# A change to a kernel

A Trainium2 kernel in Tile. Each change is traced through the code before it is run; then its result is given, and at the end why.

## The inputs

From the reference program:

~~~python
D_MODEL = 1024
BATCH = 1
SEQ = 512
DEPTH = 1
MEM_LEN = 256
EPS = 1e-6
CONV_WIDTH = 4
SSD_EXPAND = 2
SSD_WIDTH = SSD_EXPAND * D_MODEL
SSD_HEAD_DIM = 64
SSD_HEADS = SSD_WIDTH // SSD_HEAD_DIM
SSD_GROUPS = 4
SSD_STATE = 128
SSD_CHUNK = 128
SSD_CONV_CH = SSD_WIDTH + 2 * SSD_GROUPS * SSD_STATE
LRU_WIDTH = 3 * D_MODEL // 2
LRU_BLOCKS = 16
LRU_BLOCK = LRU_WIDTH // LRU_BLOCKS
LRU_C = 8.0
MEM_HEADS = 4
MEM_HEAD_DIM = D_MODEL // MEM_HEADS
N_BRANCH = 3
SPLIT_POINTS = (
    SSD_WIDTH,
    SSD_WIDTH + SSD_CONV_CH,
    SSD_WIDTH + SSD_CONV_CH + SSD_HEADS,
    SSD_WIDTH + SSD_CONV_CH + SSD_HEADS + LRU_WIDTH,
    SSD_WIDTH + SSD_CONV_CH + SSD_HEADS + 2 * LRU_WIDTH,
    SSD_WIDTH + SSD_CONV_CH + SSD_HEADS + 2 * LRU_WIDTH + D_MODEL,
)
IN_WIDTH = SSD_WIDTH + SSD_CONV_CH + SSD_HEADS + 2 * LRU_WIDTH + D_MODEL + N_BRANCH * D_MODEL
kernel_name = "hybrid_ssd_rglru_memxattn_gated_block"
_first_inputs = setup_inputs
~~~

The reference program's inputs, by name, type and shape:

~~~text
x: float32 [1, 512, 1024]
mem: float32 [1, 256, 1024]
norm_g: float32 [1, 1024]
w_in: float32 [1, 1024, 12320]
ssd_conv_w: float32 [1, 4, 3072]
ssd_conv_b: float32 [1, 3072]
ssd_dt_bias: float32 [1, 32]
ssd_a_log: float32 [1, 32]
ssd_d: float32 [1, 32]
ssd_norm_g: float32 [1, 4, 512]
lru_conv_w: float32 [1, 4, 1536]
lru_conv_b: float32 [1, 1536]
lru_w_a: float32 [1, 16, 96, 96]
lru_b_a: float32 [1, 16, 96]
lru_w_x: float32 [1, 16, 96, 96]
lru_b_x: float32 [1, 16, 96]
lru_lambda: float32 [1, 1536]
mem_norm_g: float32 [1, 1024]
w_kv: float32 [1, 1024, 2048]
w_br_ssd: float32 [1, 2048, 1024]
w_br_lru: float32 [1, 1536, 1024]
w_br_mem: float32 [1, 1024, 1024]
w_out: float32 [1, 1024, 1024]
final_g: float32 [1024]
~~~

## The kernel

This version passes the check below. Parts that the changes do not touch are left out, as marked.

~~~python
from contextlib import ExitStack, nullcontext
import concourse.bass as bass
import concourse.tile as tile
from concourse import mybir
from concourse._compat import with_exitstack
F32 = mybir.dt.float32
F32R = mybir.dt.float32r
BF16 = mybir.dt.bfloat16
AF = mybir.ActivationFunctionType
ALU = mybir.AluOpType
AX = mybir.AxisListType
PSUM = bass.MemoryType.PSUM
DRAM = bass.MemoryType.DRAM
P = 128
S = 512
D = 1024
KD = D // P
NCH = S // P
EPS = 1e-6
GROUPS = 4
HPG = 8
GCH = 512
MEM = 256
BLK = 96
OFF_Z = 0
OFF_XS = 2048
OFF_B = 4096
OFF_C = 4608
OFF_DT = 5120
OFF_LG = 5152
OFF_LX = 6688
OFF_Q = 8224
OFF_G = 9248
class WeightStream:
    def __init__(self, nc, raw_pool, w_pool, ahead, raw_ahead, lo_engines):
# ... lines 36 to 40 left out
        self.lo_engines = lo_engines
        self.raws = []
        self.subs = []
        self.raw_tiles = {}
        self.pairs = {}
        self.lo_now = None
        self.lo_of = {}
        self.n_raw = 0
        self.behind = nullcontext
        self.n_sub = 0
        self.n_used = 0
    def add_cols(self, src, c0, n):
        if n == 0:
            return
        width = P * n
        r = len(self.raws)
        self.raws.append((src[:, c0:c0 + width].rearrange("(k p) c -> p k c", p=P), KD, width))
        for s in range(n):
            self.lo_of[len(self.subs)] = self.lo_now
            self.subs.append((r, KD, P, slice(0, KD), slice(s * P, (s + 1) * P)))
    def add_rows(self, src, r0, rows, c0):
        k = rows // P
        r = len(self.raws)
        self.raws.append((src[r0:r0 + rows, c0:c0 + 512].rearrange("(k p) c -> p k c", p=P), k, 512))
        for s in range(k // 2):
            self.subs.append((r, 2, 512, slice(2 * s, 2 * s + 2), slice(0, 512)))
    def add_branch(self, src, r0, rows, c0):
        k = rows // P
        r = len(self.raws)
        self.raws.append((src[r0:r0 + rows, c0:c0 + 512].rearrange("(k p) c -> p k c", p=P), k, 512))
        for s in range(2):
            self.lo_of[len(self.subs)] = self.lo_now
            self.subs.append((r, k, 256, slice(0, k), slice(s * 256, (s + 1) * 256)))
    def _load(self, upto):
        while self.n_raw <= min(upto, len(self.raws) - 1):
            src, k, w = self.raws[self.n_raw]
            t = self.raw_pool.tile([P, k * w], F32, tag="raw", name=f"raw{self.n_raw}")
            v = t.rearrange("p (k c) -> p k c", k=k)
            self.nc.sync.dma_start(v, src)
            self.raw_tiles[self.n_raw] = v
            self.n_raw += 1
    def advance(self, upto):
        while self.n_sub <= min(upto, len(self.subs) - 1):
            i = self.n_sub
            r, k, w, ks, cs = self.subs[i]
            self._load(r + self.raw_ahead)
            src = self.raw_tiles[r][:, ks, cs]
            hi = self.w_pool.tile([P, k * w], F32R, tag="whi", name=f"whi{i}").rearrange("p (k c) -> p k c", k=k)
            lo = self.w_pool.tile([P, k * w], F32R, tag="wlo", name=f"wlo{i}").rearrange("p (k c) -> p k c", k=k)
            with self.behind() if i < 4 else nullcontext():
                self.nc.scalar.copy(hi, src)
            lo_engine = self.lo_of.get(i) or self.lo_engines[i % len(self.lo_engines)]
            lo_engine.tensor_sub(lo, src, hi)
            self.pairs[i] = (hi, lo)
            self.n_sub += 1
    def next(self):
        i = self.n_used
        self.n_used += 1
        self.advance(i + self.ahead)
        return self.pairs.pop(i)
class Order:
    def __init__(self):
        self.items = []
        self.t = 0.0
    def at(self, key, fn):
        self.items.append((key, len(self.items), fn))
    def pe(self, length, fn):
        self.at(self.t, fn)
        self.t += length
        return self.t
    def emit(self):
        for _, _, fn in sorted(self.items, key=lambda it: it[:2]):
            fn()
def spread(a_units, b_steps, part=1.0):
    na, nb = len(a_units), len(b_steps)
    done = 0
    for i, u in enumerate(a_units):
        u()
        want = min(nb, int((i + 1) * nb / (na * part) + 1e-6))
        while done < want:
            b_steps[done]()
            done += 1
    while done < nb:
        b_steps[done]()
        done += 1
# ... lines 126 to 133 left out
):
    nc = tc.nc
    x2, mem2, out2 = x[0], mem[0], out[0]
    w_in2, w_kv2 = w_in[0], w_kv[0]
    w_ssd2, w_lru2, w_mem2, w_out2 = w_br_ssd[0], w_br_lru[0], w_br_mem[0], w_out[0]
    cp = ctx.enter_context(tc.tile_pool(name="consts", bufs=1))
    hp = ctx.enter_context(tc.tile_pool(name="hT", bufs=1))
    rawp = ctx.enter_context(tc.tile_pool(name="rawp", bufs=2))
    wp = ctx.enter_context(tc.tile_pool(name="wp", bufs=3))
    accp = ctx.enter_context(tc.tile_pool(name="accp", bufs=1))
    ssd_ctx = ctx.enter_context(ExitStack())
    sc = ssd_ctx.enter_context(tc.tile_pool(name="ssdc", bufs=1))
    pp = ctx.enter_context(tc.tile_pool(name="pp", bufs=1, space=PSUM))
    dp = ctx.enter_context(tc.tile_pool(name="dp", bufs=1, space=DRAM))
    V, A, G, T = nc.vector, nc.scalar, nc.gpsimd, nc.tensor
    def ps(tag, bufs=1):
        ps.n += 1
        return pp.tile([P, 512], F32, tag=tag, name=f"{tag}{ps.n}", bufs=bufs)
    ps.n = 0
    ws = WeightStream(nc, rawp, wp, 2, 1, [G, G, V])
    ident = cp.tile([P, P], F32, name="ident")
    tri = sc.tile([P, P], F32, name="tri")
    sel = sc.tile([P, P], F32, name="sel")
# ... lines 157 to 162 left out
    ones = sc.tile([1, P], F32, name="ones")
    G.memset(ones, 1.0)
    hTh = hp.tile([P, KD, S], F32R, tag="hTh", name="hTh")
    hTl = hp.tile([P, KD, S], F32R, tag="hTl", name="hTl")
    def split(hi, lo, src, lo_engine):
        first = A.copy(hi, src)
        lo_engine.tensor_sub(lo, src, hi)
        return first
    def norm_setup(pool, g_row, tagp):
        gb = pool.tile([P, D], F32, tag="gb", name=f"{tagp}gb")
        nc.sync.dma_start(gb, g_row.partition_broadcast(P))
        return [gb[:, 0:512], gb[:, 512:1024]]
    def norm_load(pool, src2, c, tagp, bufs):
        xt = pool.tile([P, D], F32, tag="xt", name=f"{tagp}x{c}", bufs=bufs)
        nc.sync.dma_start(xt, src2[c * P:(c + 1) * P, :])
        return xt
    def norm_chunk(pool, xt, gb, c, dst_h, dst_l, tagp, tags, meanwhile=None):
        junk = pool.tile([P, D], BF16, tag="junk", name=f"{tagp}j{c}")
        st = pool.tile([P, 3], F32, tag="st", name=f"{tagp}st{c}", bufs=4)
        A.activation(junk, xt, AF.Square, accum_out=st[:, 0:1])
# ... lines 183 to 189 left out
        for kk in range(2):
            pt = ps(tags[kk % len(tags)])
            for j in range(4):
                k = kk * 4 + j
# ... lines 194 to 199 left out
    mhalf = cp.tile([P, 1], F32, name="mhalf")
    G.memset(mhalf, -0.5)
    par1 = sc.tile([P, 120], F32, name="par1")
    par2 = cp.tile([P, 72], F32, name="par2")
    parb = cp.tile([BLK, 32], F32, name="parb")
    nparb = cp.tile([BLK, 16], F32, name="nparb")
    dbc = sc.tile([P, 32], F32, name="dbc")
    nega = sc.tile([P, 32], F32, name="nega")
    dtb = sc.tile([P, 32], F32, name="dtb")
    cvec = cp.tile([P, 12], F32, name="cvec")
    cneg = cp.tile([P, 12], F32, name="cneg")
    acs = sc.tile([P, P], F32, name="acs")
    dtq = sc.tile([P, P], F32, name="dtq")
    dec = sc.tile([P, P], F32, name="dec")
    cdb = sc.tile([P, P], F32, name="cdb")
    ea = sc.tile([P, P], F32, name="ea")
    acs_d = dp.tile([P, P], F32, name="acs_d")
    def softplus(pool, dst, src, n, tagp):
        ax = pool.tile([P, n], F32, tag="sp1", name=f"{tagp}1")
        V.scalar_tensor_tensor(ax, src, -1.0, src, op0=ALU.mult, op1=ALU.max)
        e = pool.tile([P, n], F32, tag="sp2", name=f"{tagp}2")
        A.activation(e, ax, AF.Exp, scale=-1.0)
        r = pool.tile([P, n], F32, tag="sp3", name=f"{tagp}3")
        V.tensor_scalar_add(ax, e, 2.0)
        V.reciprocal(r, ax)
        z = pool.tile([P, n], F32, tag="sp4", name=f"{tagp}4")
        V.tensor_mul(z, e, r)
        w = pool.tile([P, n], F32, tag="sp5", name=f"{tagp}5")
# ... lines 228 to 231 left out
        V.scalar_tensor_tensor(r, r, 1.0, z, op0=ALU.add, op1=ALU.mult)
        V.tensor_scalar_max(e, src, 0.0)
        V.scalar_tensor_tensor(dst, r, 2.0, e, op0=ALU.mult, op1=ALU.add)
    def mm3(dst, pairs):
        n = len(pairs)
        for i, (lh, ll, rh, rl) in enumerate(pairs):
            T.matmul(dst, lhsT=lh, rhs=rh, start=(i == 0), stop=False)
            T.matmul(dst, lhsT=lh, rhs=rl, start=False, stop=False)
            T.matmul(dst, lhsT=ll, rhs=rh, start=False, stop=(i == n - 1))
    def proj(tag="pj", bufs=4):
        hi, lo = ws.next()
        pt = ps(tag, bufs)
        mm3(pt, [(hi[:, k, :], lo[:, k, :], hTh[:, k, :], hTl[:, k, :]) for k in range(KD)])
        return pt
    def rows_proj(lhs, nchunk, nk):
        pts = [ps("pj", 4) for _ in range(nchunk)]
        for kk in range(nk // 2):
            hi, lo = ws.next()
            for k2 in range(2):
                k = 2 * kk + k2
                lh, ll = lhs(k)
                for c in range(nchunk):
                    sl = slice(c * P, (c + 1) * P)
                    first, last = k == 0, k == nk - 1
                    T.matmul(pts[c], lhsT=lh[:, sl], rhs=hi[:, k2, :], start=first, stop=False)
# ... lines 257 to 259 left out
    def conv(acc, pt, wcol, bcol):
        A.activation(acc, pt, AF.Identity, scale=wcol(3), bias=bcol)
        for t in (2, 1, 0):
            k = 3 - t
            V.scalar_tensor_tensor(acc[:, k:S], pt[:, 0:S - k], wcol(t), acc[:, k:S],
                                   op0=ALU.mult, op1=ALU.add)
    def silu2(dst, src, pool, name):
        t = pool.tile([P, S], F32, tag="sil", name=name, bufs=2)
        A.activation(t, src, AF.Tanh, scale=0.5)
        V.scalar_tensor_tensor(dst, t, 1.0, src, op0=ALU.add, op1=ALU.mult)
    merged = accp.tile([P, KD, S], F32, name="merged")
    def spec_group(g, branch=None):
        ws.add_cols(w_in2, OFF_B + g * P, 1)
        ws.add_cols(w_in2, OFF_C + g * P, 1)
        ws.add_cols(w_in2, OFF_XS + g * GCH, 2)
        if branch is not None:
            spec_branch(w_ssd2, branch * GCH, GCH)
        ws.add_cols(w_in2, OFF_XS + g * GCH + 256, 2)
        if g > 0:
            for r in range(2):
                ws.add_rows(w_in2, r * 512, 512, OFF_Z + g * GCH)
    def spec_branch(w, r0, rows):
        for i in range(2):
            ws.add_branch(w, r0, rows, i * 512)
    def spec_gate(b, i0=0, i1=4):
        for i in range(i0, i1):
            ws.add_cols(w_in2, OFF_G + b * D + i * 256, 2)
    def spec_lru(off, u):
        ws.add_cols(w_in2, off + u * 384, 2)
        ws.add_cols(w_in2, off + u * 384 + 256, 1)
    spec_group(0)
    for g in range(GROUPS - 1):
        spec_group(g + 1, g - 1 if g > 0 else None)
    spec_gate(0, 0, 2)
    spec_branch(w_ssd2, 2 * GCH, GCH)
    spec_gate(0, 2, 4)
    ws.add_cols(w_in2, OFF_LX, 2)
    spec_branch(w_ssd2, 3 * GCH, GCH)
    ws.add_cols(w_in2, OFF_LX + 256, 1)
    for u in range(4):
        if u == 0:
            ws.lo_now = V
            spec_gate(1, 0, 2)
        else:
            ws.lo_now = G
            spec_branch(w_lru2, (u - 1) * 384, 384)
        ws.lo_now = V
        spec_lru(OFF_LG, u)
        if u < 3:
            spec_lru(OFF_LX, u + 1)
    spec_gate(1, 2, 4)
    ws.lo_now = G
    spec_branch(w_lru2, 3 * 384, 384)
    ws.lo_now = None
    for i in range(4):
        ws.add_cols(w_in2, OFF_Q + i * 256, 2)
    for i in range(2):
        for j in range(2):
            ws.add_cols(w_kv2, (2 * i + j) * 256, 2)
        for r in range(2):
            ws.add_rows(w_kv2, r * 512, 512, D + i * 512)
    spec_gate(2)
    for i in range(4):
        ws.add_cols(w_mem2, i * 256, 2)
    for r in range(2):
        ws.add_rows(w_out2, r * 512, 512, 0)
    with tc.tile_pool(name="dtc", bufs=1, side="right") as p1, \
            tc.tile_pool(name="ph0", bufs=1, reuse_waits="tile") as p0:
        xts, zw = [], []
        xts.append(norm_load(p0, x2, 0, "h", 4))
        grow = p0.tile([1, D], F32, name="grow")
        nc.scalar.dma_start(grow, norm_g[0].rearrange("(o d) -> o d", o=1))
# ... lines 332 to 335 left out
        for r in range(4):
            zr = p0.tile([P, 2, 512], F32, tag="zr", name=f"zr{r}", bufs=4)
            nc.sync.dma_start(zr, w_in2[r * 256:(r + 1) * 256, OFF_Z:OFF_Z + 512].rearrange("(k p) c -> p k c", p=P))
            zw.append(zr)
            if r < 3:
                xts.append(norm_load(p0, x2, r + 1, "h", 4))
        zhl = []
        def z0_split(r):
            zh = p0.tile([P, 2, 512], F32R, tag="zh", name=f"zh{r}", bufs=4)
            zl = p0.tile([P, 2, 512], F32R, tag="zl", name=f"zl{r}", bufs=4)
            split(zh, zl, zw[r], G)
            zhl.append((zh, zl))
        def z0_mm(c, r):
            zh, zl = zhl[r]
            sl = slice(c * P, (c + 1) * P)
            for k2 in range(2):
                k = 2 * r + k2
                T.matmul(zps[c], lhsT=hTh[:, k, sl], rhs=zh[:, k2, :], start=(k == 0), stop=False)
                T.matmul(zps[c], lhsT=hTh[:, k, sl], rhs=zl[:, k2, :], start=False, stop=False)
                T.matmul(zps[c], lhsT=hTl[:, k, sl], rhs=zh[:, k2, :], start=False, stop=(k == KD - 1))
        ordered = {mybir.EngineType.PE, mybir.EngineType.DVE, mybir.EngineType.Activation, mybir.EngineType.Pool}
        with tc.manual_schedule(engines=ordered):
            for c in range(NCH):
# ... lines 359 to 361 left out
                for r in range(c + 1):
                    z0_mm(c, r)
        ws.behind = lambda: tc.issue_after(last.ins)
        rest = ctx.enter_context(ExitStack())
        rest.enter_context(ws.behind())
        for c in range(NCH):
            silu2(merged[:, 4 + c, :], zps[c], p0, f"slz0_{c}")
        wdt = p1.tile([P, KD, 32], F32, name="wdt")
        nc.sync.dma_start(wdt, w_in2[:, OFF_DT:OFF_DT + 32].rearrange("(k p) c -> p k c", p=P))
        raw1 = p1.tile([120, P], F32, name="raw1")
        nc.sync.dma_start(raw1[0:96], ssd_conv_w[0].rearrange("t (j p) -> (t j) p", p=P))
        nc.sync.dma_start(raw1[96:120], ssd_conv_b[0].rearrange("(j p) -> j p", p=P))
        raw2 = p1.tile([72, P], F32, name="raw2")
        nc.sync.dma_start(raw2[0:48], lru_conv_w[0].rearrange("t (j p) -> (t j) p", p=P))
        nc.sync.dma_start(raw2[48:60], lru_conv_b[0].rearrange("(j p) -> j p", p=P))
        nc.sync.dma_start(raw2[60:72], lru_lambda[0].rearrange("(j p) -> j p", p=P))
        raw3 = p1.tile([32, BLK], F32, name="raw3")
        nc.sync.dma_start(raw3[0:16], lru_b_a[0])
        nc.sync.dma_start(raw3[16:32], lru_b_x[0])
        nc.sync.dma_start(dbc, ssd_d[0].partition_broadcast(P))
        nc.sync.dma_start(nega, ssd_a_log[0].partition_broadcast(P))
        nc.sync.dma_start(dtb, ssd_dt_bias[0].partition_broadcast(P))
        pt = ps("st")
        T.transpose(pt[:, 0:120], raw1, ident[:120, :120])
# ... lines 386 to 394 left out
        wd2 = p1.tile([P, KD, 64], F32R, name="wd2")
# ... lines 396 to 403 left out
        dtT = p1.tile([64, S], F32, name="dtT")
# ... lines 405 to 409 left out
        dtx = p1.tile([P, P], F32, name="dtx")
# ... lines 411 to 413 left out
        dtv = p1.tile([P, P], F32, name="dtv")
        softplus(p1, dtv, dtx, P, "sd")
        V.tensor_scalar_mul(dtq, dtv, 0.25)
        da = p1.tile([P, P], F32, name="da")
# ... lines 418 to 425 left out
        acsT = p1.tile([P, P], F32, name="acsT")
        V.tensor_copy(acsT, pt[:, P:2 * P])
        nc.sync.dma_start(acs_d, acsT)
        tot = p1.tile([P, P], F32, name="tot")
        V.tensor_copy(tot, pt[:, 0:P])
# ... lines 431 to 434 left out
        negl = p1.tile([P, 12], F32, name="negl")
        V.tensor_scalar_mul(negl, par2[:, 60:72], -1.0)
        spl = p1.tile([P, 12], F32, name="spl")
# ... lines 438 to 441 left out
    def chunk_heads(t, c, g):
        return t[:, c * 32 + g * HPG:c * 32 + (g + 1) * HPG].unsqueeze(2).to_broadcast([P, HPG, 64])
    def heads(ap):
        return ap.rearrange("p (h d) -> p h d", h=HPG)
    def branch_units(acc, first, yh, yl, nk):
        units = []
        pair = {}
        def unit(ct):
            if ct % 2 == 0:
                pair["w"] = ws.next()
            hi, lo = pair["w"]
            cs = slice((ct % 2) * P, (ct % 2 + 1) * P)
            pt = ps("pj", 4)
            mm3(pt, [(hi[:, k, cs], lo[:, k, cs], yh[:, k, :], yl[:, k, :]) for k in range(nk)])
            if first:
                A.copy(acc[:, ct, :], pt)
            else:
                V.tensor_add(acc[:, ct, :], pt, acc[:, ct, :])
# ... lines 460 to 462 left out
    def gate_units(tb):
        def unit(ct):
            pt = proj()
            A.activation(tb[:, ct, :], pt, AF.Tanh, scale=0.5)
        return [lambda ct=ct: unit(ct) for ct in range(KD)]
    with tc.tile_pool(name="ssd", bufs=1, reuse_waits="tile") as sp, tc.tile_pool(name="tb0", bufs=1, side="right", reuse_waits="tile") as tbp:
        tb = tbp.tile([P, KD, S], F32, name="tb_ssd")
        env = {0: {"z%d" % c: merged[:, 4 + c, :] for c in range(NCH)}}
        def conv_unit(g, kind, i):
            e = env.setdefault(g, {})
            j = {"xs": g * 4 + i, "B": 16 + g, "C": 20 + g}[kind]
            pt = proj()
            acc = sp.tile([P, S], F32, tag="acc", name=f"cv_{kind}{g}_{i}", bufs=2)
            conv(acc, pt, lambda t: par1[:, t * 24 + j:t * 24 + j + 1], par1[:, 96 + j:97 + j])
            o = sp.tile([P, S], F32, tag=kind, name=f"{kind}{g}_{i}", bufs={"xs": 8, "B": 1, "C": 1}[kind])
            silu2(o, acc, sp, f"sl_{kind}{g}_{i}")
            e[kind + str(i)] = o
        def z_unit(g):
            e = env[g]
            pts = rows_proj(lambda k: (hTh[:, k, :], hTl[:, k, :]), NCH, KD)
            for c in range(NCH):
                zt = sp.tile([P, S], F32, tag="z", name=f"z{g}_{c}", bufs=4)
                silu2(zt, pts[c], sp, f"slz{g}_{c}")
                e["z%d" % c] = zt
        def proj_units(g):
            return ([lambda: conv_unit(g, "B", 0), lambda: conv_unit(g, "C", 0)]
                    + [lambda i=i: conv_unit(g, "xs", i) for i in range(4)]
                    + ([lambda: z_unit(g)] if g > 0 else []))
        def st_prep(g):
# ... lines 492 to 496 left out
            bh = sp.tile([P, S], F32R, tag="bh", name=f"bh{g}")
            bl = sp.tile([P, S], F32R, tag="bl", name=f"bl{g}")
            split(bh, bl, pt, V)
            ch = sp.tile([P, S], F32R, tag="ch", name=f"ch{g}")
            cl = sp.tile([P, S], F32R, tag="cl", name=f"cl{g}")
            split(ch, cl, cT, G)
            pc = ps("yd")
# ... lines 504 to 506 left out
            cbm = sp.tile([P, NCH, P], F32, tag="cbm", name=f"cbm{g}")
            V.tensor_mul(cbm, pc.rearrange("p (c l) -> p c l", c=NCH),
                         tri.unsqueeze(1).to_broadcast([P, NCH, P]))
            gb = sp.tile([P, GCH], F32, tag="gbs", name=f"gbs{g}")
            nc.sync.dma_start(gb, ssd_norm_g[0, g].partition_broadcast(P))
            e.update(bh=bh, bl=bl, ch=ch, cl=cl, cbm=cbm, gb=gb)
            e["yh"] = sp.tile([P, 4, S], F32R, tag="yTh", name=f"yTh{g}")
            e["yl"] = sp.tile([P, 4, S], F32R, tag="yTl", name=f"yTl{g}")
        def st_m(g, c):
            e = env[g]
            m = sp.tile([P, HPG, P], F32, tag="m", name=f"m{g}_{c}", bufs=2)
            r0 = c * 32 + g * HPG
            nc.sync.dma_start(m, acs_d[r0:r0 + HPG, :].rearrange("h l -> (h l)").partition_broadcast(P))
            for h in range(HPG):
                V.tensor_scalar(m[:, h, :], m[:, h, :], acs[:, r0 + h:r0 + h + 1], 0.0,
                                op0=ALU.subtract, op1=ALU.min)
            A.activation(m, m, AF.Exp)
            V.tensor_mul(m, m, e["cbm"][:, c, :].unsqueeze(1).to_broadcast([P, HPG, P]))
            e["m%d" % c] = m
        def st_x(g, c):
# ... lines 527 to 530 left out
            xdt = sp.tile([P, S], F32, tag="xdt", name=f"xdt{g}_{c}", bufs=2)
            V.tensor_mul(heads(xdt), heads(pt), chunk_heads(dtq, c, g))
            dxs = sp.tile([P, S], F32, tag="dxs", name=f"dxs{g}_{c}")
# ... lines 534 to 536 left out
            if c < NCH - 1:
                xdd = sp.tile([P, S], F32, tag="xdd", name=f"xdd{g}_{c}")
                V.tensor_mul(heads(xdd), heads(xdt), chunk_heads(dec, c, g))
                xh = sp.tile([P, S], F32R, tag="xddh", name=f"xddh{g}_{c}")
                xl = sp.tile([P, S], F32R, tag="xddl", name=f"xddl{g}_{c}")
# ... lines 542 to 545 left out
                prev = sp.tile([P, S], F32, tag="prev", name=f"prev{g}_{c}", bufs=2)
# ... lines 547 to 552 left out
                ph = sp.tile([P, S], F32R, tag="prevh", name=f"prevh{g}_{c}")
                pl = sp.tile([P, S], F32R, tag="prevl", name=f"prevl{g}_{c}")
                split(ph, pl, prev, V)
                e["ph%d" % c], e["pl%d" % c] = ph, pl
        def st_y(g, c):
            e = env[g]
            sl = slice(c * P, (c + 1) * P)
            if c > 0:
                po = ps("yo")
                mm3(po, [(e["ch"][:, sl], e["cl"][:, sl], e["ph%d" % (c - 1)], e["pl%d" % (c - 1)])])
            pd = ps("yd")
# ... lines 564 to 566 left out
            y = sp.tile([P, S], F32, tag="y", name=f"y{g}_{c}", bufs=2)
# ... lines 568 to 573 left out
            junk = sp.tile([P, S], BF16, tag="junk", name=f"jk{g}_{c}")
            st = sp.tile([P, 2], F32, tag="st", name=f"st{g}_{c}", bufs=2)
            A.activation(junk, y, AF.Square, accum_out=st[:, 0:1])
            V.tensor_scalar(st[:, 1:2], st[:, 0:1], 1.0 / GCH, 16.0 * EPS, op0=ALU.mult, op1=ALU.add)
            rs = sp.tile([P, 1], F32, tag="rs", name=f"rs{g}_{c}", bufs=2)
# ... lines 579 to 581 left out
        def st_t(g, c):
            e = env[g]
            pt = ps("tr")
            for j in range(4):
                T.transpose(pt[:, j * P:(j + 1) * P], e["y%d" % c][:, j * P:(j + 1) * P], ident)
            sl = slice(c * P, (c + 1) * P)
            split(e["yh"][:, :, sl], e["yl"][:, :, sl], pt.rearrange("p (a b) -> p a b", a=4), V)
        def ssd_steps(g):
            return [lambda: st_prep(g),
                    lambda: st_m(g, 0), lambda: st_x(g, 0),
                    lambda: st_m(g, 1), lambda: st_y(g, 0), lambda: st_x(g, 1),
                    lambda: st_m(g, 2), lambda: st_t(g, 0), lambda: st_y(g, 1), lambda: st_x(g, 2),
                    lambda: st_m(g, 3), lambda: st_t(g, 1), lambda: st_y(g, 2), lambda: st_x(g, 3),
                    lambda: st_t(g, 2), lambda: st_y(g, 3),
                    lambda: st_t(g, 3)]
        spread(proj_units(0), [])
        for g in range(GROUPS):
            br = []
            if g > 0:
                e = env[g - 1]
                br = branch_units(merged, g == 1, e["yh"], e["yl"], 4)
            a = proj_units(g + 1) if g < GROUPS - 1 else gate_units(tb)
            a = a[:4] + br + a[4:]
            spread(a, ssd_steps(g), 0.8 if g < GROUPS - 1 else 0.6)
        lx0 = [proj("st", 1), proj("yo", 1)]
        e = env[GROUPS - 1]
# ... lines 608 to 613 left out
    with tc.tile_pool(name="lru", bufs=1, reuse_waits="tile") as lp, tc.manual_schedule():
        acc_l = lp.tile([P, KD, S], F32, name="acc_l")
        tb = lp.tile([P, KD, S], F32, name="tb_lru")
        lenv = {u: {"y": 0} for u in range(4)}
        o = Order()
        PROJ, HALF, BLOCK = 5.45, 2.05, 1.36
        pieces = [(b, max(b * BLK, t * P), min((b + 1) * BLK, (t + 1) * P))
                  for b in range(4) for t in range(3)
                  if max(b * BLK, t * P) < min((b + 1) * BLK, (t + 1) * P)]
        def lx(u, j):
            e = lenv[u]
            jj = u * 3 + j
            def pe():
                e["p%d" % j] = proj()
            if u == 0 and j < 2:
                e["p%d" % j] = lx0[j]
                end = o.t
            else:
                end = o.pe(PROJ, pe)
            def first():
                if j == 0:
                    e["x"] = lp.tile([P, 3, 2, S], F32R, tag="x", name=f"lx{u}")
                e["xc%d" % j] = lp.tile([P, S], F32, tag="xc", name=f"xc{u}_{j}", bufs=3)
                A.activation(e["xc%d" % j], e["p%d" % j], AF.Identity, scale=par2[:, 36 + jj:37 + jj],
                             bias=par2[:, 48 + jj:49 + jj])
            def tap(t):
                k = 3 - t
                xc = e["xc%d" % j]
                V.scalar_tensor_tensor(xc[:, k:S], e["p%d" % j][:, 0:S - k], par2[:, t * 12 + jj:t * 12 + jj + 1],
                                       xc[:, k:S], op0=ALU.mult, op1=ALU.add)
            d = 3.0 * j if u == 0 and j < 2 else 0.0
            o.at(end + d + 0.1, first)
            for n, t in enumerate((2, 1, 0)):
                o.at(end + d + 0.8 + 0.75 * n, lambda t=t: tap(t))
            o.at(end + d + 3.1, lambda: A.copy(e["x"][:, j, 0, :], e["xc%d" % j]))
            o.at(end + d + 3.8, lambda: V.tensor_sub(e["x"][:, j, 1, :], e["xc%d" % j], e["x"][:, j, 0, :]))
            e["kx%d" % j] = end + d + 4.7
        def lg(u, j):
            e = lenv[u]
            def pe():
                e["q%d" % j] = proj()
            end = o.pe(PROJ, pe)
            def half():
                e["s%d" % j] = lp.tile([P, S], F32, tag="sil", name=f"slg{u}_{j}", bufs=2)
                A.activation(e["s%d" % j], e["q%d" % j], AF.Tanh, scale=0.5)
            def rest():
                e["g%d" % j] = lp.tile([P, S], F32, tag="gt", name=f"gt{u}_{j}", bufs=3)
                V.scalar_tensor_tensor(e["g%d" % j], e["s%d" % j], 1.0, e["q%d" % j], op0=ALU.add, op1=ALU.mult)
            o.at(end + 0.1, half)
            o.at(end + 0.8, rest)
            e["kg%d" % j] = end + 1.5
        def gw(u, key):
            e = lenv[u]
            def load():
                e["gw"] = lp.tile([BLK, 8, BLK], F32, tag="gw", name=f"gw{u}")
                nc.sync.dma_start(e["gw"][:, 0:4, :], lru_w_a[0, 4 * u:4 * u + 4].rearrange("n i j -> i n j"))
                nc.sync.dma_start(e["gw"][:, 4:8, :], lru_w_x[0, 4 * u:4 * u + 4].rearrange("n i j -> i n j"))
            def hi():
                e["gwh"] = lp.tile([BLK, 8, BLK], F32R, tag="gwh", name=f"gwh{u}")
                A.copy(e["gwh"], e["gw"])
            def lo():
                e["gwl"] = lp.tile([BLK, 8, BLK], F32R, tag="gwl", name=f"gwl{u}")
                G.tensor_sub(e["gwl"], e["gw"], e["gwh"])
            o.at(key, load)
            o.at(key + 5.0, hi)
            o.at(key + 5.9, lo)
        def gather(u, b, key):
            e = lenv[u]
            def dma():
                e["b%d" % b] = lp.tile([BLK, 2, S], F32R, tag="b96", name=f"b96{u}_{b}", bufs=2)
                for (bb, lo, hi) in pieces:
                    if bb == b:
                        t = lo // P
                        nc.sync.dma_start(e["b%d" % b][lo - b * BLK:hi - b * BLK].bitcast(F32),
                                          e["x"][lo - t * P:hi - t * P, t].bitcast(F32))
            tiles = sorted({lo // P for (bb, lo, hi) in pieces if bb == b})
            o.at(max([key] + [e["kx%d" % t] for t in tiles]), dma)
        def blk(u, b):
            e = lenv[u]
            n = 4 * u + b
            def pe():
                x = e["b%d" % b]
                for kind, g0, tag in (("r", 0, ("st", "tr")[b % 2]), ("i", 4, ("yo", "yd")[b % 2])):
                    e[kind + "p%d" % b] = ps(tag)[:BLK, :]
                    mm3(e[kind + "p%d" % b], [(e["gwh"][:, g0 + b, :], e["gwl"][:, g0 + b, :], x[:, 0, :], x[:, 1, :])])
            end = o.pe(BLOCK, pe)
            def r_abs():
                e["g%db" % b] = lp.tile([BLK, 2, S], F32, tag="g96", name=f"g96{u}_{b}", bufs=2)
                e["ta%d" % b] = lp.tile([BLK, S], F32, tag="ta", name=f"ta{u}_{b}")
                A.activation(e["ta%d" % b], e["rp%d" % b], AF.Abs, bias=parb[:, n:n + 1])
            def r_low():
                A.activation(e["g%db" % b][:, 0, :], e["rp%d" % b], AF.Relu, scale=-1.0, bias=nparb[:, n:n + 1])
            def r_exp():
                A.activation(e["g%db" % b][:, 0, :], e["g%db" % b][:, 0, :], AF.Exp, scale=-1.0)
            def i_tanh():
                A.activation(e["g%db" % b][:, 1, :], e["ip%d" % b], AF.Tanh, scale=0.5, bias=parb[:, 16 + n:17 + n])
            def r_mul():
                g = e["g%db" % b][:, 0, :]
                V.scalar_tensor_tensor(g, e["ta%d" % b], 1.0, g, op0=ALU.add, op1=ALU.mult)
            def back():
                if b == 0:
                    e["ri"] = lp.tile([P, 3, 2, S], F32, tag="ri", name=f"ri{u}")
                for (bb, lo, hi) in pieces:
                    if bb == b:
                        t = lo // P
                        nc.sync.dma_start(e["ri"][lo - t * P:hi - t * P, t], e["g%db" % b][lo - b * BLK:hi - b * BLK])
            o.at(end - 0.5, r_abs)
            o.at(end + 0.1, r_low)
            o.at(end + 0.8, lambda: A.activation(e["ta%d" % b], e["ta%d" % b], AF.Tanh, scale=0.5))
            o.at(end + 1.4, r_exp)
            o.at(end + 2.0, i_tanh)
            o.at(end + 2.1, r_mul)
            o.at(end + 3.0, back)
            e["kb%d" % b] = end + 7.6
            return end
        def states(u):
            e = lenv[u]
            def i_mul(j):
                i = e["ri"][:, j, 1, :]
                V.scalar_tensor_tensor(i, i, 1.0, e["xc%d" % j], op0=ALU.add, op1=ALU.mult)
            def th_tanh(j):
                jj = u * 3 + j
                if j == 0:
                    e["th"] = lp.tile([P, 3, S], F32, tag="th", name=f"th{u}")
                A.activation(e["th"][:, j, :], e["ri"][:, j, 0, :], AF.Tanh, scale=cneg[:, jj:jj + 1])
            def a_exp(j):
                jj = u * 3 + j
                A.activation(e["ri"][:, j, 0, :], e["ri"][:, j, 0, :], AF.Exp, scale=cvec[:, jj:jj + 1])
            def a_sq(j):
                e["sq%d" % j] = lp.tile([P, S], F32, tag="sil", name=f"sq{u}_{j}", bufs=2)
                A.activation(e["sq%d" % j], e["ri"][:, j, 0, :], AF.Square)
            def th_mul(j):
                t = e["th"][:, j, :]
                V.scalar_tensor_tensor(t, e["sq%d" % j], 1.0, t, op0=ALU.add, op1=ALU.mult)
            def b_mul(j):
                i = e["ri"][:, j, 1, :]
                V.tensor_mul(i, i, e["th"][:, j, :])
            def scan(j):
                V.tensor_tensor_scan(e["th"][:, j, :], e["ri"][:, j, 0, :], e["ri"][:, j, 1, :], 0.0,
                                     op0=ALU.mult, op1=ALU.add)
            def y_mul(j):
                V.scalar_tensor_tensor(e["ri"][:, j, 1, :], e["th"][:, j, :], 0.25, e["g%d" % j],
                                       op0=ALU.mult, op1=ALU.mult)
            def y_hi(j):
                if j == 0:
                    e["yh"] = lp.tile([P, 3, S], F32R, tag="yh", name=f"lyh{u}")
                    e["yl"] = lp.tile([P, 3, S], F32R, tag="yl", name=f"lyl{u}")
                A.copy(e["yh"][:, j, :], e["ri"][:, j, 1, :])
            def y_lo(j):
                V.tensor_sub(e["yl"][:, j, :], e["ri"][:, j, 1, :], e["yh"][:, j, :])
                e["y"] += 1
            for j in range(3):
                t = e["kb%d" % (j + 1)]
                for d, fn in ((0.0, i_mul), (0.0, th_tanh), (0.7, a_exp), (1.4, a_sq), (2.1, th_mul)):
                    o.at(t + d, lambda fn=fn, j=j: fn(j))
            o.at(t + 2.8, lambda: A.activation(e["th"], e["th"], AF.Sqrt))
            t += 5.6
            for j in range(3):
                o.at(t + 3.0 * j, lambda j=j: b_mul(j))
                o.at(t + 3.0 * j + 0.7, lambda j=j: scan(j))
                y = max(t + 3.0 * (j + 1) + 0.75, e["kg%d" % j])
                o.at(y, lambda j=j: y_mul(j))
                o.at(y + 0.8, lambda j=j: y_hi(j))
                o.at(y + 1.5, lambda j=j: y_lo(j))
        def branch(u, after):
            e = lenv[u]
            pair = {}
            def pe(ct):
                assert e["y"] == 3
                if ct % 2 == 0:
                    pair["w"] = ws.next()
                hi, lo = pair["w"]
                cs = slice((ct % 2) * P, (ct % 2 + 1) * P)
                pair[ct] = ps("pj", 4)
                mm3(pair[ct], [(hi[:, k, cs], lo[:, k, cs], e["yh"][:, k, :], e["yl"][:, k, :]) for k in range(3)])
            def add(ct):
                if u == 0:
                    A.copy(acc_l[:, ct, :], pair[ct])
                else:
                    V.tensor_add(acc_l[:, ct, :], pair[ct], acc_l[:, ct, :])
            for ct in range(KD):
                end = o.pe(HALF, lambda ct=ct: pe(ct))
                o.at(end + 0.1, lambda ct=ct: add(ct))
                after(ct, end)
        gps = {}
        def gate(ct):
            def pe():
                gps[ct] = proj()
            end = o.pe(PROJ, pe)
            o.at(end + 0.1, lambda: A.activation(tb[:, ct, :], gps[ct], AF.Tanh, scale=0.5))
        gw(0, o.t)
        for j in range(3):
            lx(0, j)
        ends = {}
        for u in range(4):
            if u == 0:
                gather(u, 0, 0.0)
                gather(u, 1, 0.0)
                for b, g in enumerate((0, 1, 2, 3)):
                    gate(g)
                    if b == 0:
                        continue
                    end = blk(u, b - 1)
                    if b < 3:
                        gather(u, b + 1, end + 0.1)
            else:
                gather(u, 0, 0.0)
                gather(u, 1, 0.0)
                def after(ct, end, u=u):
                    if ct % 2:
                        end = blk(u, ct // 2)
                        if ct // 2 < 2:
                            gather(u, ct // 2 + 2, end + 0.1)
                branch(u - 1, after)
            for j in range(3):
                lg(u, j)
                if u == 0 and j == 0:
                    blk(u, 3)
            states(u)
            if u < 3:
                gw(u + 1, o.t)
                for j in range(3):
                    lx(u + 1, j)
        for ct in range(4, KD):
            gate(ct)
        def out_ct(ct, end):
            def fn():
                V.scalar_tensor_tensor(acc_l[:, ct, :], tb[:, ct, :], 1.0, acc_l[:, ct, :], op0=ALU.add, op1=ALU.mult)
                G.tensor_add(merged[:, ct, :], merged[:, ct, :], acc_l[:, ct, :])
            o.at(end + 0.9, fn)
        branch(3, out_ct)
        o.emit()
    with tc.tile_pool(name="att", bufs=1, reuse_waits="tile") as ap, ExitStack() as ctx2:
        tb = ap.tile([P, KD, S], F32, tag="tbx", name="tb_mem")
        kh = ap.tile([P, KD, MEM], F32R, tag="kh", name="kh")
        kl = ap.tile([P, KD, MEM], F32R, tag="kl", name="kl")
        vh = ap.tile([P, 2, D], F32R, tag="vh", name="vh")
        vl = ap.tile([P, 2, D], F32R, tag="vl", name="vl")
        qenv = {}
        def q_unit(t):
            pt = proj()
            if t % 2 == 0:
                qenv["h%d" % (t // 2)] = (ap.tile([P, 2, S], F32R, tag="qyh", name=f"qh{t}", bufs=4),
                                          ap.tile([P, 2, S], F32R, tag="qyl", name=f"ql{t}", bufs=4))
            qh, ql = qenv["h%d" % (t // 2)]
            split(qh[:, t % 2, :], ql[:, t % 2, :], pt, V)
        mTh = ap.tile([P, KD, MEM], F32R, name="mTh")
        mTl = ap.tile([P, KD, MEM], F32R, name="mTl")
        with tc.tile_pool(name="memp", bufs=1, reuse_waits="tile") as norm_p:
# ... lines 863 to 870 left out
        def k_unit(kt):
            hi, lo = ws.next()
            pt = ps("pj", 4)
            mm3(pt[:, 0:MEM], [(hi[:, k, :], lo[:, k, :], mTh[:, k, :], mTl[:, k, :]) for k in range(KD)])
            split(kh[:, kt, :], kl[:, kt, :], pt[:, 0:MEM], V)
        def v_unit(i):
            pts = rows_proj(lambda k: (mTh[:, k, :], mTl[:, k, :]), 2, KD)
            for m in range(2):
                sl = slice(i * 512, (i + 1) * 512)
                split(vh[:, m, sl], vl[:, m, sl], pts[m], V)
        for kt in range(4):
            k_unit(kt)
        v_unit(0)
        with tc.tile_pool(name="att2", bufs=1, reuse_waits="tile") as bp:
            ys = []
            def att_step(h, cc):
                qh, ql = qenv["h%d" % h]
                if cc == 0:
                    qenv["p%d" % h] = (bp.tile([P, 2, S], F32R, tag="pTh", name=f"pTh{h}"),
                                       bp.tile([P, 2, S], F32R, tag="pTl", name=f"pTl{h}"))
                pTh, pTl = qenv["p%d" % h]
                pt = ps(("st", "yo")[cc])
                for i in range(2):
                    sl = slice((2 * cc + i) * P, (2 * cc + i + 1) * P)
                    mm3(pt[:, i * MEM:(i + 1) * MEM],
                        [(qh[:, d, sl], ql[:, d, sl], kh[:, 2 * h + d, :], kl[:, 2 * h + d, :]) for d in range(2)])
                st = bp.tile([P, 4, 2], F32, tag="ast", name=f"ast{h}_{cc}", bufs=2)
                V.reduce_max(st[:, 0, :], pt.rearrange("p (i m) -> p i m", i=2), axis=AX.X)
                V.tensor_scalar_mul(st[:, 1, :], st[:, 0, :], -0.0625)
                pr = bp.tile([P, 2, MEM], F32, tag="pr", name=f"pr{h}_{cc}", bufs=2)
                for i in range(2):
                    A.activation(pr[:, i, :], pt[:, i * MEM:(i + 1) * MEM], AF.Exp, scale=0.0625,
                                 bias=st[:, 1, i:i + 1], accum_out=st[:, 2, i:i + 1])
                V.reciprocal(st[:, 3, :], st[:, 2, :])
# ... lines 905 to 907 left out
                for m in range(2):
                    for i in range(2):
                        o = (2 * m + i) * P
                        T.transpose(ptr[:, o:o + P], pr[:, i, m * P:(m + 1) * P], ident)
                sl = slice(cc * 2 * P, (cc + 1) * 2 * P)
                split(pTh[:, :, sl], pTl[:, :, sl], ptr.rearrange("p (m s) -> p m s", m=2), V)
            def av_step(h):
                pTh, pTl = qenv["p%d" % h]
                yh = ap.tile([P, 2, S], F32R, tag="qyh", name=f"myh{h}", bufs=4)
                yl = ap.tile([P, 2, S], F32R, tag="qyl", name=f"myl{h}", bufs=4)
                ys.append((yh, yl))
                for d in range(2):
                    t = 2 * h + d
                    pt = ps("pj", 4)
                    dsl = slice(t * P, (t + 1) * P)
                    mm3(pt, [(vh[:, m, dsl], vl[:, m, dsl], pTh[:, m, :], pTl[:, m, :]) for m in range(2)])
                    split(yh[:, d, :], yl[:, d, :], pt, V)
# ... lines 925 to 930 left out
            for ct in range(KD):
                hi, lo = ws.next()
                pt = ps("pj", 4)
                mm3(pt, [(hi[:, k, :], lo[:, k, :], ys[k // 2][0][:, k % 2, :], ys[k // 2][1][:, k % 2, :])
# ... lines 935 to 937 left out
                if ct % 4 == 0:
                    mhl.append(tuple(ap.tile([P, 4, S], F32R, tag=t, name=f"m{t}{ct}")
# ... lines 940 to 942 left out
        op = ctx2.enter_context(tc.tile_pool(name="outp", bufs=1, reuse_waits="tile"))
        xr = ap.tile([P, NCH, D], F32, tag="tbx", name="xr")
        nc.sync.dma_start(xr, x2.rearrange("(c p) d -> p c d", p=P))
        gb = op.tile([P, D], F32, name="fgb")
        nc.sync.dma_start(gb, final_g.partition_broadcast(P))
        stats = [op.tile([P, 4], F32, name=f"ost{c}") for c in range(NCH)]
        def half_done(c, i, pt):
            xc, st = xr[:, c, i * 512:(i + 1) * 512], stats[c]
            V.scalar_tensor_tensor(xc, pt, 0.5, xc, op0=ALU.mult, op1=ALU.add)
            junk = op.tile([P, 512], BF16, tag="junk", name=f"oj{c}_{i}")
            A.activation(junk, xc, AF.Square, accum_out=st[:, 0:1])
            if i == 0:
                V.tensor_scalar(st[:, 1:2], st[:, 0:1], 1.0 / D, EPS, op0=ALU.mult, op1=ALU.add)
            else:
                V.scalar_tensor_tensor(st[:, 2:3], st[:, 0:1], 1.0 / D, st[:, 1:2], op0=ALU.mult, op1=ALU.add)
                G.tensor_tensor(st[:, 3:4], st[:, 2:3], mhalf, op=ALU.pow)
            V.tensor_mul(xc, xc, gb[:, i * 512:(i + 1) * 512])
        pts = rows_proj(lambda k: tuple(m[:, k % 4, :] for m in mhl[k // 4]), NCH, KD)
        woh = hp.tile([P, KD, 512], F32R, tag="hTh", name="woh")
        wol = hp.tile([P, KD, 512], F32R, tag="hTl", name="wol")
        for r in range(2):
            wr = rawp.tile([P, 2048], F32, tag="raw", name=f"rawo{r}").rearrange("p (k c) -> p k c", k=4)
            nc.sync.dma_start(wr, w_out2[r * 512:(r + 1) * 512, 512:1024].rearrange("(k p) c -> p k c", p=P))
            for i, en in ((0, G), (1, V)):
                k2 = slice(4 * r + 2 * i, 4 * r + 2 * i + 2)
                split(woh[:, k2, :], wol[:, k2, :], wr[:, 2 * i:2 * i + 2, :], en)
        for c in range(NCH):
            half_done(c, 0, pts[c])
        for c in range(NCH):
            sl = slice(c * P, (c + 1) * P)
            pt = ps("pj", 4)
            mm3(pt, [(mhl[k // 4][0][:, k % 4, sl], mhl[k // 4][1][:, k % 4, sl], woh[:, k, :], wol[:, k, :])
# ... lines 975 to 980 left out
_INS = ['x', 'mem', 'norm_g', 'w_in', 'ssd_conv_w', 'ssd_conv_b', 'ssd_dt_bias', 'ssd_a_log', 'ssd_d',
        'ssd_norm_g', 'lru_conv_w', 'lru_conv_b', 'lru_w_a', 'lru_b_a', 'lru_w_x', 'lru_b_x',
        'lru_lambda', 'mem_norm_g', 'w_kv', 'w_br_ssd', 'w_br_lru', 'w_br_mem', 'w_out', 'final_g']
_OUTS = [((1, 512, 1024), 'float32')]
def kernel(**inputs):
# ... lines 986 to 992 left out
    for name in _INS:
        a = _np.ascontiguousarray(inputs[name])
        arrays[f"in_{name}_dram"] = a
        args.append(nc.dram_tensor(f"in_{name}_dram", a.shape, _mybir.dt.from_np(a.dtype), kind="ExternalInput").ap())
    for i, (shape, dtype) in enumerate(_OUTS):
        dt = _mybir.dt.from_np(_np.dtype(dtype))
        args.append(nc.dram_tensor(f"out_{i}_dram", shape, dt, kind="ExternalOutput").ap())
# ... lines 1000 to 1004 left out
~~~

## The check

Each version is built for the chip and then run in the instruction-level simulator with its race detector on. The run must end, and the outputs must be finite and agree with the reference within bounds. A version can fail by a data race, a semaphore race, a deadlock, NaN or inf, wrong values, a read of memory that it has not written, or a refusal by the build. The simulator fills memory that was never written with NaN and refuses most reads of bytes that still belong to an earlier tile. Tile gives a tile its slot at its first write; tiles of one tag take their slots in the order in which the code first writes them, while other ready work may be reordered; a deadlock over slots is found when the kernel is built.

## Change 1, to the kernel above

~~~diff
--- before.py
+++ after.py
@@ -58,6 +58,12 @@
         for s in range(n):
             self.lo_of[len(self.subs)] = self.lo_now
             self.subs.append((r, KD, P, slice(0, KD), slice(s * P, (s + 1) * P)))
+    def add_two(self, src, c0, c1):
+        r = len(self.raws)
+        self.raws.append(([src[:, c:c + P].rearrange("(k p) c -> p k c", p=P) for c in (c0, c1)], KD, 2 * P))
+        for s in range(2):
+            self.lo_of[len(self.subs)] = self.lo_now
+            self.subs.append((r, KD, P, slice(0, KD), slice(s * P, (s + 1) * P)))
     def add_rows(self, src, r0, rows, c0):
         k = rows // P
         r = len(self.raws)
@@ -76,7 +82,11 @@
             src, k, w = self.raws[self.n_raw]
             t = self.raw_pool.tile([P, k * w], F32, tag="raw", name=f"raw{self.n_raw}")
             v = t.rearrange("p (k c) -> p k c", k=k)
-            self.nc.sync.dma_start(v, src)
+            if isinstance(src, list):
+                for i, part in enumerate(src):
+                    self.nc.sync.dma_start(v[:, :, i * P:(i + 1) * P], part)
+            else:
+                self.nc.sync.dma_start(v, src)
             self.raw_tiles[self.n_raw] = v
             self.n_raw += 1
     def advance(self, upto):
@@ -304,9 +314,12 @@
             ws.lo_now = G
             spec_branch(w_lru2, (u - 1) * 384, 384)
         ws.lo_now = V
-        spec_lru(OFF_LG, u)
         if u < 3:
-            spec_lru(OFF_LX, u + 1)
+            ws.add_two(w_in2, OFF_LG + u * 384, OFF_LX + (u + 1) * 384)
+            ws.add_cols(w_in2, OFF_LG + u * 384 + 128, 2)
+            ws.add_cols(w_in2, OFF_LX + (u + 1) * 384 + 128, 2)
+        else:
+            spec_lru(OFF_LG, u)
     spec_gate(1, 2, 4)
     ws.lo_now = G
     spec_branch(w_lru2, 3 * 384, 384)
@@ -724,7 +737,7 @@
             o.at(end + 2.0, i_tanh)
             o.at(end + 2.1, r_mul)
             o.at(end + 3.0, back)
-            e["kb%d" % b] = end + 7.6
+            e["kb%d" % b] = end + 8.2
             return end
         def states(u):
             e = lenv[u]
@@ -767,14 +780,14 @@
                 for d, fn in ((0.0, i_mul), (0.0, th_tanh), (0.7, a_exp), (1.4, a_sq), (2.1, th_mul)):
                     o.at(t + d, lambda fn=fn, j=j: fn(j))
             o.at(t + 2.8, lambda: A.activation(e["th"], e["th"], AF.Sqrt))
-            t += 5.6
+            t += 4.8
             for j in range(3):
                 o.at(t + 3.0 * j, lambda j=j: b_mul(j))
                 o.at(t + 3.0 * j + 0.7, lambda j=j: scan(j))
-                y = max(t + 3.0 * (j + 1) + 0.75, e["kg%d" % j])
+                y = max(t + 3.0 * (j + 1) + 2.5, e["kg%d" % j])
                 o.at(y, lambda j=j: y_mul(j))
-                o.at(y + 0.8, lambda j=j: y_hi(j))
-                o.at(y + 1.5, lambda j=j: y_lo(j))
+                o.at(y + 2.0, lambda j=j: y_hi(j))
+                o.at(y + 3.0, lambda j=j: y_lo(j))
         def branch(u, after):
             e = lenv[u]
             pair = {}
@@ -809,13 +822,14 @@
             if u == 0:
                 gather(u, 0, 0.0)
                 gather(u, 1, 0.0)
-                for b, g in enumerate((0, 1, 2, 3)):
-                    gate(g)
-                    if b == 0:
-                        continue
-                    end = blk(u, b - 1)
-                    if b < 3:
-                        gather(u, b + 1, end + 0.1)
+                gate(0)
+                gate(1)
+                gather(u, 2, blk(u, 0) + 0.1)
+                gate(2)
+                gather(u, 3, blk(u, 1) + 0.1)
+                blk(u, 2)
+                gate(3)
+                blk(u, 3)
             else:
                 gather(u, 0, 0.0)
                 gather(u, 1, 0.0)
@@ -825,15 +839,18 @@
                         if ct // 2 < 2:
                             gather(u, ct // 2 + 2, end + 0.1)
                 branch(u - 1, after)
-            for j in range(3):
-                lg(u, j)
-                if u == 0 and j == 0:
-                    blk(u, 3)
-            states(u)
             if u < 3:
                 gw(u + 1, o.t)
+                lg(u, 0)
+                lx(u + 1, 0)
+                lg(u, 1)
+                lg(u, 2)
+                lx(u + 1, 1)
+                lx(u + 1, 2)
+            else:
                 for j in range(3):
-                    lx(u + 1, j)
+                    lg(u, j)
+            states(u)
         for ct in range(4, KD):
             gate(ct)
         def out_ct(ct, end):
~~~

### Trace

1. The diff, hunk by hunk.
 - `add_two`: registers one raw of width 256 from two separate 128-column sources, and two subs.
 - `_load`: if `src` is a list, issues two DMAs into halves of one `raw` tile.
 - Spec loop, u = 0..2: the order becomes LG block 0, LX block 0 of u+1, LG blocks 1 and 2, LX blocks 1 and 2. u = 3 keeps `spec_lru`.
 - `kb`: `end + 7.6` becomes `end + 8.2`; it only shifts order keys.
 - `states`: the `t`, `y_mul`, `y_hi` and `y_lo` keys change (tags `th`, `ri`, `yh`, `yl`).
 - u = 0 block order: gate0, gate1, blk0, gate2, blk1, blk2, gate3, blk3 (tags `ta`, `g96`, `b96`, PSUM `st`/`tr`/`yo`/`yd`).
 - Tail of each u: `gw(u+1)`, then lg and lx of u+1 interleaved, then `states(u)`.

2. Weight order. Is every `ws.next()` matched with its own sub? Before the loop, `lx0` takes two LX subs and `lx(0, 2)` the third. gate(0..3) take the four subs of `spec_gate(1, 0, 2)`. Then lg0, lx0', lg1, lg2, lx1', lx2' are called. The spec gives `add_two` = (lg0, lx0'), `add_cols(OFF_LG + u*384 + 128, 2)` = (lg1, lg2), and `add_cols(OFF_LX + (u+1)*384 + 128, 2)` = (lx1', lx2'). For u = 1 and 2, `spec_branch(w_lru2, (u - 1) * 384, 384)` comes first, and `branch(u - 1)` consumes first. For u = 3, lg0..2 come from `spec_lru`, then gates 4..7 and branch(3). Every call matches.

3. The raw tile. `[P, 8*256]` is 8192 bytes per partition, as in the other two-column raws. The two DMAs write `v[:, :, 0:128]` and `v[:, :, 128:256]`, together the whole tile. Sub s reads `slice(s * P, (s + 1) * P)`, exactly one half. Each source is `[P, 8, 128]`, the same shape as its destination. Tile tracks both writes. Nothing unwritten is read.

4. Keys of u = 0, from o.t = 0. lx(0,2) ends at 5.45, gate0 at 10.90, gate1 at 16.35, blk0 at 17.71, gate2 at 23.16, blk1 at 24.52. blk2 follows directly with `BLOCK` = 1.36 and ends at 25.88. gate3 ends at 31.33 and blk3 at 32.69. Before the change a gate or an lg stood between any two blocks, so consecutive ends were 6.81 apart.

5. Tag `ta`: does one slot survive blocks 1.36 apart? `e["ta%d" % b] = lp.tile([BLK, S], F32, tag="ta", ...)` has no `bufs`, and the pool is `bufs=1`. The tile is first written by `r_abs` at end - 0.5 and last read by `r_mul` at end + 2.1. Consecutive ends must therefore be at least 2.6 apart. Sorted entries around blk1 and blk2 are:
 - 24.02 ACT r_abs(1), writes ta1
 - 24.52 PE blk2
 - 24.62 ACT r_low(1), and the gather of b3
 - 25.32 ACT Tanh on ta1
 - 25.38 ACT r_abs(2), first write of ta2
 - 25.92 ACT r_exp(1)
 - 25.98 ACT r_low(2)
 - 26.52 ACT i_tanh(1)
 - 26.62 DVE r_mul(1), reads ta1 and g1

6. Follow the waits. r_abs(2) needs the only `ta` slot, which is released after r_mul(1) has read ta1. `V.scalar_tensor_tensor(g, e["ta%d" % b], 1.0, g, ...)` reads g1 after `r_exp` rewrote it, so r_mul(1) needs r_exp(1). r_exp(1) is an ACT instruction emitted after r_abs(2). The block is opened with `tc.manual_schedule()`, so the emitted order is the engine's order, and the Trainium skill's PSUM page describes the ScalarE queue as strict FIFO. The cycle is r_abs(2) → r_mul(1) → r_exp(1) → r_abs(2).

7. Could the scheduler lift r_exp(1) above r_abs(2)? Outside a manual schedule ready work may be reordered, and r_exp(1) depends only on r_low(1). Here the whole `lru` pool lies under `tc.manual_schedule()` with no engine list, whereas the earlier use names four engines. The kernel computes sorted keys precisely to fix this order. Reading the default as ordering ACT is the natural sense, though its definition is not printed.

8. Other resources of the adjacent blocks. `b96` has two slots: gather(0,3) at 24.62 takes b1's slot, whose last reader, blk1's PE work, has key 23.16. PSUM: blk2 uses `st`/`yo`, whose blk0 readers end at key 19.71, before 24.52. `g96` has two slots: g2 is first written at 25.98 and `back(0)` is at 20.71. Only `ta` conflicts.

9. Interleaved tail, u = 0: lg0 ends at 38.14, lx(1,0) 43.59, lg1 49.04, lg2 54.49, lx(1,1) 59.94, lx(1,2) 65.39. `xc` has three slots; xc(1,0) is written at 43.69 and its predecessor's last read `i_mul(0)` is at kb1 = 32.72. x(1) is first written at 46.69, after the last gather at 24.62. kb3 = 40.89 gives t = 45.69, y for j = 2 is 57.19, and `y_lo` is at 60.19. That precedes branch(0) at 65.39, so `assert e["y"] == 3` holds.

10. A middle trip from branch start T: block ends at T+5.46, 10.92, 16.38 and 21.84, far enough apart for `ta`. gwh(u+1) is written at T+26.84, after the last block's PE key T+20.48. i_mul(0) at T+19.12 precedes xc(u+1,0) at T+32.84. `y_lo(2)` at T+49.34 precedes T+54.54. In u = 3 branch(3) starts at T+59.99. `sil` tiles live 0.7 each in two slots; the u = 0 sq keys 34.12, 35.48 and 42.29 never put three live at once. No further cycle appears.

11. Weighing. The weight reordering and tail keys close. The adjacency of blk1 and blk2 at u = 0 leaves the single `ta` slot wanted by r_abs(2) while its release stands behind it on the same ordered queue. This cycle does not depend on run-time timing and should be met when slots are assigned. The forecast is a deadlock over slots found at build; the remaining doubt is whether the manual schedule really keeps ACT in emitted order.

Verdict before the run: it deadlocks (chance of passing: 5 in 100).

### Result

The version deadlocked.

~~~text
DeadlockException: Deadlock detected!
Tile ta0_2_4030 (needed by I-4031, InstActivation from kernel.py::716) is waiting for a slot of tag 'ta' of pool 'lru' (bufs=1); all of that tag's slots are held by ta0_1_4015.
Tile yd190_4077 (needed by I-4078, InstMatmult from kernel.py::248) is waiting for a slot of tag 'yd' of pool 'pp' (bufs=1); all of that tag's slots are held by yd185_4009.
If the tiles on a line above must be live at the same time, raise bufs= for their tag or give some of them another tag.
  line 1017, in kernel: with _tile.TileContext(nc, schedule_with_timeline_sim=True) as tc:
~~~

## Trying a fix

Steps 5 and 6 found it: `ta0_2` (I-4031, `r_abs(2)`) wants the slot of `ta0_1`, because `blk(u, 2)` directly follows `blk(u, 1)`. `yd190` waiting on `yd185` is blk3 behind the stalled ScalarE. A repair must space the blocks at least 2.6 apart.

~~~diff
--- before.py
+++ after.py
@@ -824,8 +824,8 @@
                 gather(u, 1, 0.0)
                 gate(0)
+                gather(u, 2, blk(u, 0) + 0.1)
                 gate(1)
-                gather(u, 2, blk(u, 0) + 0.1)
+                gather(u, 3, blk(u, 1) + 0.1)
                 gate(2)
-                gather(u, 3, blk(u, 1) + 0.1)
                 blk(u, 2)
                 gate(3)
~~~

Block ends become 12.26, 19.07, 25.88 and 32.69, so each `r_mul` precedes the next `r_abs` and blk3 still ends before lg0. Blk0 now starts at 10.90, after gather 0 at 4.7, `gwl` at 5.9 and the last `yo` tap at 5.3. Gathers 2 and 3 move to 12.36 and 19.17, after their `b96` slots' readers. No extra memory is needed; the remaining risk is a hidden fault in the interleaved tail. Chance of passing: 88 in 100.

The patched version passed the check.

The run confirms that the `ta` cycle is gone and that the tail passes the check; the patched version was not run on a chip. "A repair must space the blocks at least 2.6 apart" is too strict: the cycle of step 6 needs a gap under 1.9, and later ACT and DVE keys for block 2 would also do. The patch cures the fault, keeping blk3's end at 32.69 but giving up gate1 as slack before blk0.

## Why change 1 failed

The code's slot count and emission order under `tc.manual_schedule()` decide it: an engine's instruction may not wait for a slot whose release depends on a later instruction of the same engine. The earlier passing kernel has the same `ta` lines and was protected at u = 0 by the gate or lg between blocks, which kept ends 6.81 apart.

On a chip. The build stops while the instructions are being ordered, so no program exists and nothing reaches a chip.

The trace in hindsight. Steps 5 and 6 decided it: the trace found the `ta` pair and the cycle behind it, which the message does not spell out. Step 5 overstates one bound: "Consecutive ends must therefore be at least 2.6 apart". The cycle of step 6 needs r_abs(2) ahead of r_exp(1), so it closes only for a gap under 1.4 + 0.5 = 1.9; the actual 1.36 is below both. Step 7 rested on a guess about `manual_schedule()` without an engine list, and the results support it: ACT kept the emitted order. Step 1's "Tail of each u" holds only for u below 3: at u = 3 the code runs its three `lg` calls and then `states(u)`, with no `gw` or `lx`. The patched version keeps the weight reordering of steps 2 and 3 and the tail keys of steps 9 and 10, except that at u = 0 blocks 0 and 1, gathers 2 and 3, and the states keys that hang on block 1, come 5.45 earlier, and gates 1 and 2 come 1.36 later.

To carry over. When a change moves two pieces of work closer together under a manual schedule, compare, for each tag, the key of a tile's first write with the keys of every use of the tile whose slot it takes and of everything those uses wait for: on the writer's own engine none of these may come later.
